# A change to a kernel

A Trainium2 kernel in raw Bass. Each change is traced through the code before it is run; then its result is given, and at the end why.

## The inputs

From the reference program:

~~~python
D_MODEL = 1024
BATCH = 1
SEQ = 256
DEPTH = 2
DEC_BATCH = 8
DEC_SEQ = 16
PAST_LEN = 128
CHUNK = 64
N_META = 16
MIX_WIDTH = D_MODEL
ATTN_WIDTH = MIX_WIDTH // 2
POOL_WIDTH = MIX_WIDTH - ATTN_WIDTH
HEAD_DIM = 64
N_HEADS = ATTN_WIDTH // (2 * HEAD_DIM)
POOL_WINDOWS = (2, 4, 8, 16)
N_POOL_GROUPS = len(POOL_WINDOWS)
POOL_GROUP_WIDTH = POOL_WIDTH // N_POOL_GROUPS
POOL_STATE = max(POOL_WINDOWS) - 1
IN_COLS = 3 * ATTN_WIDTH + POOL_WIDTH
N_EXPERTS = 16
N_EXPERT_GROUPS = 4
EXPERTS_PER_GROUP = N_EXPERTS // N_EXPERT_GROUPS
TOP_K = 2
D_EXPERT = D_MODEL // 2
Q_BLOCK = 128
ALPHA = (2 * DEPTH) ** 0.25
BETA = (8 * DEPTH) ** -0.25
LN_EPS = 1e-5
kernel_name = 'hybrid_stream_diffattn_pool_grouped_moe'
_drawn_inputs = setup_inputs
def setup_inputs(seed: int = 0) -> dict:
    key = jax.random.key(seed)
    ks = jax.random.split(key, 24)
    f32 = jnp.float32
    def nrm(k, shape, scale):
        return jax.random.normal(k, shape, f32) * scale
    v_col_scale = jnp.ones((IN_COLS,), f32).at[2 * ATTN_WIDTH:3 * ATTN_WIDTH].set(BETA)
    return {
        'x_prompt': nrm(ks[0], (BATCH, SEQ, D_MODEL), 1.0),
        'x_sample': nrm(ks[1], (DEC_BATCH, DEC_SEQ, D_MODEL), 1.0),
        'cache_k': nrm(ks[2], (DEPTH, DEC_BATCH, PAST_LEN, N_HEADS, 2 * HEAD_DIM), 1.0),
        'cache_v': nrm(ks[3], (DEPTH, DEC_BATCH, PAST_LEN, N_HEADS, 2 * HEAD_DIM), BETA),
        'state_pool': nrm(ks[4], (DEPTH, DEC_BATCH, POOL_STATE, POOL_WIDTH), 1.0),
        'meta_tokens': nrm(ks[5], (N_META, D_MODEL), 1.0),
        'ln_in_g': 1.0 + nrm(ks[6], (D_MODEL,), 0.05),
        'ln_in_b': nrm(ks[7], (D_MODEL,), 0.02),
        'w_in': nrm(ks[8], (DEPTH, D_MODEL, IN_COLS), D_MODEL ** -0.5) * v_col_scale,
        'lambda_qk': nrm(ks[9], (DEPTH, 4, HEAD_DIM), 0.1),
        'subln_w': 1.0 + nrm(ks[10], (DEPTH, 2 * HEAD_DIM), 0.05),
        'w_pool': nrm(ks[11], (DEPTH, N_POOL_GROUPS, POOL_GROUP_WIDTH, POOL_GROUP_WIDTH), POOL_GROUP_WIDTH ** -0.5),
        'pool_scale': 1.0 + nrm(ks[12], (DEPTH, POOL_WIDTH), 0.1),
        'w_out': nrm(ks[13], (DEPTH, MIX_WIDTH, D_MODEL), MIX_WIDTH ** -0.5 * BETA),
        'ln1_g': 1.0 + nrm(ks[14], (DEPTH, D_MODEL), 0.05),
        'ln1_b': nrm(ks[15], (DEPTH, D_MODEL), 0.02),
        'router_w': nrm(ks[16], (D_MODEL, N_EXPERTS), D_MODEL ** -0.5),
        'router_b': nrm(ks[17], (N_EXPERTS,), 0.01),
        'w_gate': nrm(ks[18], (DEPTH, N_EXPERTS, D_MODEL, D_EXPERT), D_MODEL ** -0.5),
        'w_up': nrm(ks[19], (DEPTH, N_EXPERTS, D_MODEL, D_EXPERT), D_MODEL ** -0.5),
        'w_down': nrm(ks[20], (DEPTH, N_EXPERTS, D_EXPERT, D_MODEL), D_EXPERT ** -0.5 * BETA),
        'ln2_g': 1.0 + nrm(ks[21], (DEPTH, D_MODEL), 0.05),
        'ln2_b': nrm(ks[22], (DEPTH, D_MODEL), 0.02),
    }
def setup_inputs(seed=0):
    import zlib
    import numpy as np
    out = dict(_drawn_inputs(seed))
    spreads = {}
    factors = {}
    for name, (base, spread) in spreads.items():
        noise = np.random.default_rng([zlib.crc32(name.encode()), seed]).standard_normal(out[name].shape)
        drawn = base * np.exp(spread * noise) if base else spread * noise
        out[name] = __import__('jax').numpy.asarray(drawn.astype(out[name].dtype))
    for name, factor in factors.items():
        out[name] = (out[name] * factor).astype(out[name].dtype)
    return out
~~~

## The kernel

This version passes the check below. Parts that the changes do not touch are left out, as marked.

~~~python
from contextlib import ExitStack
import numpy as np
import concourse.bass as bass
from concourse import mybir
F32 = mybir.dt.float32
F32R = mybir.dt.float32r
I32 = mybir.dt.int32
U32 = mybir.dt.uint32
ALU = mybir.AluOpType
ACT = mybir.ActivationFunctionType
X = mybir.AxisListType.X
DEPTH, D, NMETA, SEQ, DB, DS, PAST = 2, 1024, 16, 256, 8, 16, 128
P = 128
KT = D // P
# ... lines 15 to 17 left out
WIDE = NTOK + 2
TC = [16, 144, 272, 0]
TN = [128, 128, 128, 16]
# ... lines 21 to 127 left out
def program(nc, t, o):
    ctx = ExitStack()
    with ctx:
# ... lines 131 to 137 left out
        def sem(name):
            return ctx.enter_context(nc.semaphore(name))
        PS = ctx.enter_context(nc.psum_tensor("PS", [P, 8, 512], F32))
        ring = sb("ring", [P, SLOTS, CH])
        H = sb("H", [P, 4, D])
        FT = sb("FT", [P, KT, WIDE])
        QK = sb("QK", [P, 2 * HEADS * NTOK])
        CT = sb("CT", [P, C_END - 0])
        M = sb("M", [P, 7216])
# ... lines 147 to 204 left out
        xg = [M[:, 1024 * i:1024 * i + 1024] for i in range(2)]
# ... lines 206 to 212 left out
        FTlo = rounded("FTlo", "FT", 0, KT * WIDE)[:, :].rearrange("p (k n) -> p k n", k=KT)
        diag = [N[:, 1536 + 128 * i:1664 + 128 * i] for i in range(4)]
        wo_hi = [rounded(f"wo_hi{i}", "ring", s * CH, CH)[:, :].rearrange("p (k n) -> p k n", k=KT)
                 for i, s in enumerate((1, 4))]
        XOq = rounded("XOq", "QK", 0, 2 * NTOK)[:, :].rearrange("p (k n) -> p k n", k=2)
        XOhi = rounded("XOhi", "FT", 0, KT * WIDE)[:, :].rearrange("p (k n) -> p k n", k=KT)
        OTlo = rounded("OTlo", "M", 2048, HEADS * NTOK)[:, :].rearrange("p (k n) -> p k n", k=HEADS)
        D4lo = rounded("D4lo", "DD", 0, 4 * NTOK)[:, :].rearrange("p (k n) -> p k n", k=4)
        h_hi, h_lo = rounded("h_hi", "M", 6656, 512), rounded("h_lo", "DD", 1024, 512)
        h_hi_end, h_lo_end = rounded("h_hi_end", "M", 2048, 512), rounded("h_lo_end", "M", 2560, 512)
        ob = [M[:, 4096 + 1024 * i:5120 + 1024 * i] for i in range(2)]
        hid = M[:, 6144:6656]
        gb = M[:, 3648:5696].rearrange("p (k n) -> p k n", k=2)
        gb_two = M[:, 0:2048].rearrange("p (k n) -> p k n", k=2)
        END = DEPTH - 1
        seat_gate = N[:, 400:416]
        at_two = N[:, 416:432].rearrange("p (t k e) -> p t k e", t=4, k=2)
        at_end = N[:, 432:440].rearrange("p (t e) -> p t e", t=4)
        spread = rounded("spread", "N", 440, 2 * NTOK)[:, :].rearrange("p (e n) -> p e n", e=2)
        seat_end = [N[:, 1300 + 512 * e:1812 + 512 * e].rearrange("p (t s) -> p t s", t=4) for e in range(2)]
        ob_hi = [rounded(f"ob_hi{i}", "M", 4096 + 1024 * i, 1024) for i in range(2)]
        ob_lo = [x_hi[1], x_lo[1]]
        zeros = H[64:P, 3, :]
        SUM_BANKS = [5, 2, 0, 5]
        TURN_BANKS = [(4, 7), (2, 3), (5, 6), (1, 1)]
        square_rows = M[:, 2048:3072]
        lq = N[:, 2048:2560].rearrange("p (l n) -> p l n", l=DEPTH)
        Z1 = [N[:, 2816 + 1024 * i:3840 + 1024 * i] for i in range(2)]
        Z2 = [N[:, 1024 * i:1024 * i + 1024] for i in range(2)]
        gained1 = Z1
        gained_rows = [N[:, 2816 + 1024 * i:3840 + 1024 * i] for i in range(2)]
        xs = nc.dram_tensor("xs", (NTOK, D), F32, kind="Internal").ap()
        ys = [nc.dram_tensor(f"ys{l}", (2 * NTOK, D), F32, kind="Internal").ap() for l in range(DEPTH)]
        us = nc.dram_tensor("us", (DEPTH, DB, DS, AW), F32, kind="Internal").ap()
        landed = [sem(f"slot_landed{s}") for s in range(SLOTS)]
        x_in = [sem(f"x_in{j}") for j in range(4)]
        early_in, consts_in, lq_in, gb_in = sem("early_in"), sem("consts_in"), sem("lq_in"), sem("gb_in")
        ck_in, cv_in = sem("ck_in"), sem("cv_in")
        state_in, wpool_in = sem("state_in"), sem("wpool_in")
        lam_sum, lam_exp, lam_done, qz_zero = sem("lam_sum"), sem("lam_exp"), sem("lam_done"), sem("qz_zero")
        dve_step, pool_step, act_step = sem("dve_step"), sem("pool_step"), sem("act_step")
        ln_var, ln_rstd, z_done, h_done = sem("ln_var"), sem("ln_rstd"), sem("z_done"), sem("h_done")
        hx_ps, hx_dve, hx_act = sem("hx_ps"), sem("hx_dve"), sem("hx_act")
        k_turned, k_kept = sem("k_turned"), sem("k_kept")
        rw_gained, rw_in = sem("rw_gained"), sem("rw_in")
        ft_hi, wp_hi_done, wp_lo_done = sem("ft_hi"), sem("wp_hi_done"), sem("wp_lo_done")
        ft_lo = [sem(f"ft_lo{l}") for l in range(DEPTH)]
        proj_ps, proj_sb, qz_done = sem("proj_ps"), sem("proj_sb"), sem("qz_done")
        task_ps, task_act, task_dve = sem("task_ps"), sem("task_act"), sem("task_dve")
# ... lines 262 to 273 left out
        xg_in = [sem(f"xg_in{i}") for i in range(2)]
        xg_zero = sem("xg_zero")
        xt_ps, xt_hi, xt_lo = sem("xt_ps"), sem("xt_hi"), sem("xt_lo")
        up_hi, up_lo, up_used = sem("up_hi"), sem("up_lo"), sem("up_used")
        down_hi, down_lo, down_used = sem("down_hi"), sem("down_lo"), sem("down_used")
        silu_done, hid_done = sem("silu_done"), sem("hid_done")
        ht_ps, ht_hi, ht_lo, o_sb = sem("ht_ps"), sem("ht_hi"), sem("ht_lo"), sem("o_sb")
        scat = [sem(f"scattered{i}") for i in range(2)]
        round_closed = sem("round_closed")
        h_scaled, mean_done = sem("h_scaled"), sem("mean_done")
        zeros_set, ys_zero = sem("zeros_set"), sem("ys_zero")
        share_ps, share_in = sem("share_ps"), sem("share_in")
        end_hi, h_turned, first_kept = sem("end_hi"), sem("h_turned"), sem("first_kept")
        half_end, end_lo = sem("half_end"), sem("end_lo")
        y_in = [sem(f"y_in{i}") for i in range(4)]
        comb = sem("combined")
        y_out = sem("y_out")
        rank_moved = sem("rank_moved")
        last_mean = sem("last_mean")
        seat0_done, shared = sem("seat0_done"), sem("shared")
        xt_half_ps, xt_half_hi, xt_half_lo = sem("xt_half_ps"), sem("xt_half_hi"), sem("xt_half_lo")
# ... lines 295 to 300 stand in the diff
        sum_kept, rest_in, ys_again = ([sem(f"{what}{l}") for l in range(DEPTH)]
                                       for what in ("sum_kept", "rest_in", "ys_again"))
        block = ctx.enter_context(nc.Block())
        OUT_SLOT = (0, 2)
        DENSE = [2, 1, 2, 1, 0, 0]
        def dense_use(s, l, rb):
            return DENSE[s] * l + PAIRS * rb
        def round_use(s, l, rb, r):
            return DENSE[s] * (l + 1) + PAIRS * (rb + r)
        def w_chunk(m):
            h, c = m // 4, m % 4
            lo = w_lo[:, h * CH:(h + 1) * CH]
            return (a.rearrange("p (k n) -> p k n", k=KT)[:, :, c * P:(c + 1) * P] for a in (ring[:, h, :], lo))
        def first_column(l, m):
            return NMETA if m % 4 == Q_ and l + 1 == DEPTH else 0
        def wp(n):
            return wp_hi[n % 4][:, :].rearrange("p (k e) -> p k e", k=KT)
        def quarter(s, j):
            c = s * CH + j * SUB
            return ring[:, s, j * SUB:(j + 1) * SUB], w_lo[:, c:c + SUB]
        def wo(half, quarter):
# ... lines 322 to 348 left out
        def order(q):
            return (0, 1, 3, 2) if q == 0 else tuple(tiles_of((q - 1) // 2))
# ... lines 351 to 357 left out
        LN2 = [2, 4]
        TURNED = [0, 4, 8, 8]
        DVE_TURNS = 4
        def sum_count(l, n):
            return sum(len(order(LN2[m])) for m in range(l)) + n + 1
        def scattered_count(l, r, seated):
            return 16 * (PAIRS * r - l - (0 if seated else 1))
        def result_rows(l, k, j):
            return ys[l][NTOK * k + P * j:NTOK * k + P * j + TN[j], :]
# ... lines 367 to 377 left out
        def _(sp):
            def load(s, view):
                n = view.shape[-1]
                sp.dma_start(ring[:, s, :].rearrange("p (k n) -> p k n", n=n), view).then_inc(landed[s], 16)
# ... lines 382 to 385 left out
            def load_up(l, e, s, E, dense):
                for n, (w, was) in enumerate((("w_gate", dense[0]), ("w_up", dense[1]))):
                    if was is None:
                        sp.wait_ge(up_used, 8 * E - 12 + 4 * n)
                    else:
                        sp.wait_ge(*was)
                    load(s + n, expert_pairs(t[w], l, e))
            def load_down(l, e, s, E, was):
                if was is None:
                    sp.wait_ge(down_used, 4 * E - 4)
                else:
                    sp.wait_ge(*was)
                load(s, expert(t["w_down"], l, e))
            def round_(l, E0, first_round):
                d = [(proj_ps, 16 * l + 1 + max(POS[4 * h + c] for c in range(4))) for h in range(HEADS)]
                projected = (op_ps, 4 * l + len(tiles_of(l)))
                if first_round:
                    sp.wait_ge(*d[3])
                    load(3, expert_pairs(t["w_gate"], l, 1))
                    load_down(l, 0, 5, E0, (proj_ps, 16 * (l + 1)))
                    load_up(l, 0, 0, E0, [projected] * 2)
                    sp.wait_ge(*projected)
                    load(4, expert_pairs(t["w_up"], l, 1))
                    sp.wait_ge(xg_in[1], 16 * (PAIRS * rb + 1))
                    load_down(l, 1, 2, E0 + 1, projected)
                    load_up(l, 2, 0, E0 + 2, [None] * 2)
                else:
                    load_up(l, 0, 0, E0, [None] * 2)
                    load_up(l, 1, 3, E0 + 1, [None] * 2)
                    load_down(l, 0, 5, E0, None)
                    load_up(l, 2, 0, E0 + 2, [None] * 2)
                    load_down(l, 1, 2, E0 + 1, None)
                load_up(l, 3, 3, E0 + 3, [None] * 2)
                load_down(l, 2, 5, E0 + 2, None)
                with sp.Fori(2, PAIRS) as i:
                    e = 2 * i
                    load_up(l, e, 0, E0 + e, [None] * 2)
                    load_down(l, e - 1, 2, E0 + e - 1, None)
                    load_up(l, e + 1, 3, E0 + e + 1, [None] * 2)
                    load_down(l, e, 5, E0 + e, None)
            def load_in(l, s, more, rb):
                if l > 0:
                    last = [(up_used, 128 * more + 116), (up_used, 128 * more + 120), (down_used, 64 * rb),
                            (up_used, 128 * more + 124)]
                    sp.wait_ge(*last[s])
                load(s, t["w_in"][l, :, s * 512:(s + 1) * 512].rearrange("(k p) n -> p k n", p=P))
            rb = 0
            sp.dma_start(H[:, 0, :], t["x_prompt"][0, 0:P, :]).then_inc(x_in[0], 16)
            sp.dma_start(H[:, 1, :], t["x_prompt"][0, P:2 * P, :]).then_inc(x_in[1], 16)
            sp.dma_start(H[0:NMETA, 3, :], t["meta_tokens"]).then_inc(x_in[3], 16)
            sp.dma_start(H[:, 2, :], t["x_sample"].rearrange("b t n -> (b t) n")).then_inc(x_in[2], 16)
            for l in range(DEPTH):
                if l > 0:
                    for j in range(4):
                        sp.wait_ge(y_in[j], 32 * l)
                for s in (1, 3, 2) if l > 0 else range(4):
                    load_in(l, s, more if l > 0 else 0, rb)
                    if l == 0 and s == 0:
                        for k, row in ((0, t["ln_in_g"]), (1, t["ln_in_b"])):
                            sp.dma_start(gb[:, k, :], row.partition_broadcast(P)).then_inc(gb_in, 16)
                        sp.dma_start(lq.rearrange("p l n -> p (l n)"),
                                     t["lambda_qk"].rearrange("l i d -> (l i d)").partition_broadcast(P)
                                     ).then_inc(lq_in, 16)
                        sp.dma_start(CT[:, C_EARLY:C_END], t["table"][:, C_EARLY:C_END]).then_inc(consts_in, 16)
                for half, s in enumerate(OUT_SLOT):
                    sp.wait_ge(proj_ps, 16 * l + 1 + max(POS[4 * s + c] for c in range(4)))
                    load(s, t["w_out"][l, :, 512 * half:512 * half + 512].rearrange("(k p) n -> p k n", p=P))
                    if l == 0:
                        if half == 0:
                            sp.wait_ge(zeros_set, 1)
                        sp.dma_start(ys[half][0:768, :].rearrange("(a p) n -> p a n", p=64),
# ... lines 457 to 462 stand in the diff
                with sp.If(more > 0):
                    with sp.Fori(1, R) as r:
                        load_down(l, NE - 1, 2, 16 * (rb + r) - 1, None)
                        round_(l, 16 * (rb + r), False)
                rb = rb + R
                if l + 1 < DEPTH:
                    load_in(l + 1, 0, more, rb)
                load_down(l, NE - 1, 2, 16 * rb - 1, None)
                sp.wait_ge(xt_ps, 16 * rb)
                for k, row in ((0, t["ln2_g"][l]), (1, t["ln2_b"][l])):
                    sp.dma_start(gb_two[:, k, :], row.partition_broadcast(P)).then_inc(gb_in, 16)
            for j in tiles_of(DEPTH - 1):
                dst = o["y_prompt"][0, P * j:P * (j + 1), :] if j < 2 else o["y_sample"].rearrange("b t n -> (b t) n")
                if j < 2:
                    sp.wait_ge(h_done, ln_count(LN2[-1], j))
                    sp.dma_start(dst, H[:, j, :]).then_inc(y_out, 16)
                    continue
                for half in range(2):
                    sp.wait_ge(h_done, ln_count(LN2[-1], j) + half)
                    sp.dma_start(dst[:, 512 * half:512 * (half + 1)], H[:, j, 512 * half:512 * (half + 1)]
                                 ).then_inc(y_out, 16)
            sp.wait_ge(y_out, 64)
        @block.tensor
        def _(pe):
# ... lines 487 to 503 left out
            def turn_sum(l, n):
# ... lines 505 to 509 left out
                for ks in (range(DVE_TURNS), range(DVE_TURNS, KT)):
                    for k in ks:
                        bank, at = turned_at(q, n, k)
                        mm = pe.transpose(PS[:, bank, at:at + TN[j]], H[0:TN[j], j, k * P:(k + 1) * P],
                                          ident[0:TN[j], 0:TN[j]])
                    mm.then_inc(hx_ps, 1)
            def turn_h(l, n):
                j = order(LN2[l])[n]
# ... lines 518 to 521 left out
                for k in range(KT):
                    at = turn_at(n, k)
                    mm = pe.matmul(PS[:, TURN_BANKS[n][k // 4], at:at + TN[j]], H[0:TN[j], j, k * P:(k + 1) * P],
                                   diag[n][0:TN[j], 0:TN[j]], start=True, stop=True)
                mm.then_inc(h_turned, 1)
            def logits(l, n):
# ... lines 528 to 532 left out
                for k in range(KT):
                    mm = pe.matmul(PS[0:TN[j], 4, 0:NE], FT[:, k, TC[j]:TC[j] + TN[j]], rwg[:, k, :], start=(k == 0),
# ... lines 535 to 704 left out
            def av(l, i):
# ... lines 706 to 719 left out
                else:
# ... lines 721 to 727 left out
                    pe.sem_inc(cv_used, 1)
# ... lines 729 to 830 left out
            def first_x(l, n):
# ... lines 832 to 835 left out
                for k in range(KT):
                    mm = pe.matmul(PS[:, 2 + k // 4, k % 4 * P:(k % 4 + 1) * P], H[0:TN[j], j, k * P:(k + 1) * P],
# ... lines 838 to 851 left out
            def route(l):
# ... lines 853 to 870 left out
                first_x(l, last).then_inc(xt_ps, 1)
# ... lines 872 to 874 left out
            def moe_round(l, rb, r, seated):
                def turn_x(i, par):
# ... lines 877 to 881 left out
                    for k in range(KT):
                        mm = pe.transpose(PS[:, 2 + k // 4, k % 4 * P:(k % 4 + 1) * P],
                                          xg[par][:, k * P:(k + 1) * P], ident)
                    mm.then_inc(xt_ps, 1)
# ... lines 886 to 949 left out
                def down_end(E, bank):
# ... lines 951 to 962 left out
                    pe.sem_inc(down_used, 2)
# ... lines 964 to 970 left out
                def end_sum(n, e):
                    j = order(LN2[l])[n]
# ... lines 973 to 981 left out
                def end_sums():
# ... lines 983 to 990 left out
                    for n in range(2, len(order(LN2[l]))):
# ... lines 992 to 1076 left out
        def _(dve):
# ... lines 1078 to 1086 left out
            def ln_front(q, j):
                n = TN[j]
                st = stats[0:n, j, :]
                for half in range(2):
                    c = did(dve.bn_stats(st[:, 6 * half:6 * half + 6], H[0:n, j, half * 512:(half + 1) * 512]))
                after(c)
                then(dve.bn_aggr(st[:, 12:14], st[:, 0:12]))
                dve.tensor_scalar(st[:, 14:15], st[:, 13:14], EPS, None, ALU.add).then_inc(ln_var, 1)
            def ln_z(n):
# ... lines 1096 to 1101 left out
                dve.tensor_scalar(Z2[n % 2][0:rows], H[0:rows, j, :], st[:, 12:13], st[:, 15:16], ALU.subtract,
                                  ALU.mult).then_inc(z_done, 1)
            def ln_h_gain(q, n, out):
# ... lines 1105 to 1107 left out
                return did(dve.scalar_tensor_tensor(out, H[0:TN[j], j, :], stats[0:TN[j], j, 12:13],
                                                    gb[0:TN[j], 0, :], ALU.subtract, ALU.mult))
            def ln_h_shift(q, n, src, gained_at):
                j = order(q)[n]
                after(gained_at)
                dve.scalar_tensor_tensor(H[0:TN[j], j, :], src, stats[0:TN[j], j, 15:16], gb[0:TN[j], 1, :], ALU.mult,
                                         ALU.add).then_inc(h_done, 1)
            def turned_h(n):
# ... lines 1116 to 1119 left out
                for k in range(DVE_TURNS):
                    c = C_LN + k
                    bank, at = turned_at(0, n, k)
                    last = dve.tensor_scalar(FT[:, k, TC[j]:TC[j] + TN[j]], PS[:, bank, at:at + TN[j]],
                                             CT[:, c:c + 1], CT[:, c + KT:c + KT + 1], ALU.mult, ALU.add)
                last.then_inc(hx_dve, 1)
            def turned_sum(q, n):
# ... lines 1127 to 1129 left out
                dve.tensor_copy(FT[:, 0:DVE_TURNS, TC[j]:TC[j] + TN[j]],
                                PS[:, bank, :].rearrange("p (k n) -> p k n", k=DVE_TURNS)[:, :, 0:TN[j]]
                                ).then_inc(hx_dve, 1)
            def router_gained(l):
# ... lines 1134 to 1138 left out
                for k, x in enumerate((rwg, rwb)):
                    last = did(dve.tensor_reduce(rw_sum[:, k, :], x[:, :, :].rearrange("p k e -> p e k"), X, ALU.add))
                after(last)
                dve.sem_inc(rw_gained, 1)
# ... lines 1143 to 1150 left out
            def ft_rest(q, n):
# ... lines 1152 to 1154 left out
                dve.tensor_tensor(FTlo[:, :, c], FT[:, :, c], FThi[:, :, c].bitcast(F32), ALU.subtract
# ... lines 1156 to 1164 left out
            def front(l, i):
# ... lines 1166 to 1171 left out
                if kind == "meta":
                    xm = x[0:NMETA].rearrange("p m n -> p (m n)")[:, 0:128].rearrange("p (g n) -> p g n", g=8)
                    mx = small[0:NMETA, 48:56]
                    then(dve.tensor_tensor(xm.rearrange("p (m h) n -> p m (h n)", m=2), PS[0:NMETA, 2:4, 0:64],
                                           CT[0:NMETA, C_DM:C_DM + 128].rearrange("p (m n) -> p m n", m=2), ALU.add))
# ... lines 1177 to 1181 left out
                then(dve.scalar_tensor_tensor(x[:, :, 0:n], CT[:, col:col + n].unsqueeze(1).broadcast_to([P, 2, n]),
                                              SLOPES[h] / SCALE, PS[:, 2:4, 0:n], ALU.mult, ALU.add))
                then(dve.tensor_reduce(sm[:, 0:2], x[:, :, 0:n], X, ALU.max))
                dve.tensor_scalar(sm[:, 2:4], sm[:, 0:2], -SCALE, None, ALU.mult).then_inc(score_max, 1)
            def back(l, i):
# ... lines 1187 to 1192 left out
                if kind == "meta":
                    xm = x[0:NMETA].rearrange("p m n -> p (m n)")[:, 0:128].rearrange("p (g n) -> p g n", g=8)
                    s = small[0:NMETA, 56:64]
                    then(dve.tensor_reduce(s, xm, X, ALU.add))
# ... lines 1197 to 1201 left out
                    w_read[i] = did(dve.tensor_tensor(
                        Wt[0:NMETA, 0:64].rearrange("p (h n) -> p h n", h=HEADS), xm[:, 0:4, :], xm[:, 4:8, :],
                        ALU.add))
                else:
# ... lines 1206 to 1210 left out
                    w_read[i] = did(dve.scalar_tensor_tensor(Wt[:, 0:n], x[:, 1, 0:n], sm[:, 8:9], Wt[:, 0:n],
                                                             ALU.mult, ALU.add))
                after(w_read[i])
                dve.sem_inc(w_done, 1)
# ... lines 1215 to 1232 left out
            def o_scale(l, i):
                dve.wait_ge(rs_done, BASE[l] + i + 1)
                if UNITS[l][i][0] == "meta":
# ... lines 1236 to 1240 left out
                    dve.sem_inc(task_dve, 1)
                    dve.sem_inc(o_scaled, 1)
# ... lines 1243 to 1253 left out
            def choose(l, n, offset_at, placed_at, between=None):
# ... lines 1255 to 1268 left out
                then(dve.scalar_tensor_tensor(sel[p], e, rcp[p, 0:1], rb_[p], ALU.mult, ALU.add))
                s4 = sel[p].rearrange("p (g e) -> p g e", g=NG)
                c = did(dve.tensor_tensor(pairs6[p, :, 0:3], s4[:, :, 0:3], s4[:, :, 1:4], ALU.add))
                c = did(dve.tensor_tensor(pairs6[p, :, 3:5], s4[:, :, 0:2], s4[:, :, 2:4], ALU.add))
                c = did(dve.tensor_tensor(pairs6[p, :, 5:6], s4[:, :, 0:1], s4[:, :, 3:4], ALU.add))
# ... lines 1274 to 1280 left out
                then(dve.tensor_tensor(t0[p].rearrange("p (g e) -> p g e", g=NG), s4,
                                       pen[p].unsqueeze(2).broadcast_to([TN[j], NG, EPG]), ALU.add))
# ... lines 1283 to 1286 left out
                dve.tensor_tensor(mask[p, j, :], oh[p, j, 0, :], oh[p, j, 1, :], ALU.add).then_inc(mask_done, 1)
# ... lines 1288 to 1299 left out
            def seat(l, n):
# ... lines 1301 to 1309 left out
                dve.sem_inc(rank_read, 1)
                placed_at = did(dve.tensor_reduce(place[p, j, :], wide2[p], X, ALU.add))
                if n + 1 == len(order(LN1[l])):
                    made_hot(l, n, placed_at)
                    then(dve.tensor_tensor(counts[p], rank, mask[p, j, :], ALU.add))
                return placed_at
            def index(rb, r, bank):
                dve.wait_ge(idx_ps, rb + r + 1)
                dve.tensor_scalar(idx[:, :, :], PS[:, bank, 0:2 * NE].rearrange("p (k e) -> p k e", k=2), FAR, None,
                                  ALU.add).then_inc(idx_ready, 1)
                return dve.tensor_copy(seat_gate, PS[:, bank, 2 * NE:3 * NE])
            def last_share(l, partial):
                dve.wait_ge(share_ps, l + 1)
                after(partial)
                dve.tensor_tensor(seat_gate, seat_gate, PS[:, 5, 0:NE], ALU.add).then_inc(share_in, 1)
            def count_rounds(l):
# ... lines 1326 to 1329 left out
                then(dve.tensor_reduce(many[0:1, 3:4], many[0:1, 0:3], X, ALU.add))
# ... lines 1331 to 1345 left out
            def moe_round(l, rb, r, seated):
# ... lines 1347 to 1395 left out
                def last_rest(half):
# ... lines 1397 to 1400 left out
                    if half == 1:
                        dve.wait_ge(end_lo, 2 * l + 2)
                        dve.sem_inc(o_sb, 1)
                def end_places():
# ... lines 1405 to 1410 left out
                    for p, T in groups:
                        c = did(dve.tensor_tensor(at_end[p, T], at_two[p, T, 0, :], at_two[p, T, 1, :], ALU.add))
# ... lines 1413 to 1468 left out
                    split_up(0, 0, 0, range(3))
                    turned(0, 0)
                pair(0, True, False)
                with dve.Fori(1, PAIRS - 1) as i:
                    pair(i, False, False)
                pair(PAIRS - 1, False, True)
                if seated:
                    dve.wait_ge(routed, l + 1)
                    more = dve.value_load(more_rounds[0:1, 0:1], min_val=0, max_val=3)
                hid_turned(PAIRS - 1, 1, (h_hi_end, h_lo_end))
                if seated:
                    split_down(PAIRS - 1, 1, range(4))
                    first_rest()
                    last_rest(0)
                    last_rest(1)
                    return more
                else:
                    split_down(PAIRS - 1, 1, range(2))
                    result(PAIRS - 1, 0)
                    split_down(PAIRS - 1, 1, range(2, 4))
            def sum_added(l, n, accum_out):
                j = order(LN2[l])[n]
                bank = SUM_BANKS[n]
                dve.wait_ge(sum_ps, sum_count(l, n))
                dve.wait_ge(y_in[j], 32 * (l + 1))
                h = H[0:TN[j], j, :].rearrange("p (b n) -> p b n", b=2)
                return dve.scalar_tensor_tensor(h, PS[0:TN[j], bank:bank + 2, :], 1.0, h, ALU.mult,
                                                ALU.add, accum_out=accum_out)
            def mean_taken(l, n):
                j = order(LN2[l])[n]
                st = stats[0:TN[j], j, :]
                c = did(sum_added(l, n, st[:, 12:13]))
                after(c)
                dve.sem_inc(first_kept if n == 0 else comb, 1)
                dve.tensor_scalar(st[:, 13:14], st[:, 12:13], -1.0 / D, None, ALU.mult).then_inc(mean_done, 1)
            def gained_here(l, n):
                j = order(LN2[l])[n]
                p = slice(0, TN[j])
                if n == 0:
                    dve.wait_ge(gb_in, 32 * (LN2[l] + 1))
                dve.wait_ge(mean_done, sum_count(l, n))
                dve.wait_ge(ln_var, ln_count(LN2[l], n))
                dve.scalar_tensor_tensor(H[p, j, :], H[p, j, :], stats[p, j, 13:14], gb_two[p, 0, :], ALU.add,
                                         ALU.mult).then_inc(h_gained, 1)
            def bias_rest(l):
                b = C_LN + 16 * LN2[l] + KT
                dve.wait_ge(bias_hi, 1)
                dve.tensor_tensor(FTlo[:, :, NTOK:WIDE], CT[:, b:b + KT].unsqueeze(2).broadcast_to([P, KT, 2]),
                                  FThi[:, :, NTOK:WIDE].bitcast(F32), ALU.subtract).then_inc(ft_lo[l + 1], 1)
            def rows_finished(l):
                dve.wait_ge(h_turned, 4)
                dve.wait_ge(ln_rstd, ln_count(LN2[l], 3))
                for n, j in enumerate(tiles_of(l + 1)):
                    dve.scalar_tensor_tensor(H[:, j, :], H[:, j, :], stats[:, j, 15:16], gb_two[:, 1, :], ALU.mult,
                                             ALU.add).then_inc(h_done, 2 if n == 2 else 1)
            def gained(l, n):
                j = order(LN2[l])[n]
                p = slice(0, TN[j])
                if n == 0:
                    dve.wait_ge(gb_in, 32 * (LN2[l] + 1))
                dve.wait_ge(mean_done, sum_count(l, n))
                return did(dve.scalar_tensor_tensor(gained_rows[n % 2][p], H[p, j, :], stats[p, j, 13:14],
                                                    gb_two[p, 0, :], ALU.add, ALU.mult))
            def shifted(l, n, c, parts=(slice(0, D),)):
                j = order(LN2[l])[n]
                p = slice(0, TN[j])
                after(c)
                dve.wait_ge(ln_rstd, ln_count(LN2[l], n))
                for d in parts:
                    dve.scalar_tensor_tensor(H[p, j, d], gained_rows[n % 2][p, d], stats[p, j, 15:16],
                                             gb_two[p, 1, d], ALU.mult, ALU.add).then_inc(h_done, 1)
            def turned_rest(l, n):
                j = order(LN2[l])[n]
# ... lines 1542 to 1548 left out
            def other_rounds(l, rb, R):
                for n in range(len(tiles_of(l))):
                    sum_added(l, n, None).then_inc(sum_kept[l], 1)
                    if n == 0:
                        dve.wait_ge(sum_kept[l], 1)
                        dve.sem_inc(first_kept, 1)
# ... lines 1555 to 1561 left out
            def closing(l):
                if l + 1 == DEPTH:
# ... lines 1564 to 1570 left out
                    shifted(l, 2, gain_at, (slice(0, 512), slice(512, D)))
# ... lines 1572 to 1610 left out
            for l in range(DEPTH):
                then(dve.tensor_tensor(l4[:, l, 0:4:2, :], l4[:, l, 0:4:2, :], l4[:, l, 1:4:2, :], ALU.mult))
                last = dve.tensor_reduce(lam[:, 2 + 2 * l:4 + 2 * l], l4[:, l, 0:4:2, :], X, ALU.add)
                last.then_inc(lam_sum, 1)
            for n in range(4):
                h = H[0:TN[order(0)[n]], order(0)[n], :]
# ... lines 1617 to 1621 left out
            for l in range(DEPTH):
                then(dve.tensor_tensor(lam[:, l:l + 1], lam[:, 3 + 2 * l:4 + 2 * l], lam[:, 2 + 2 * l:3 + 2 * l],
                                       ALU.subtract))
                then(dve.tensor_scalar(lam[:, l:l + 1], lam[:, l:l + 1], -LAM_INIT[l], None, ALU.add))
# ... lines 1626 to 1628 left out
            for l in range(DEPTH):
# ... lines 1630 to 1653 left out
                for n, j in enumerate(tiles):
# ... lines 1655 to 1659 left out
                    c = did(dve.scalar_tensor_tensor(H[0:rows, j, :], H[0:rows, j, :], ALPHA,
                                                     PS[0:rows, b:b + 2, :].rearrange("p k n -> p (k n)"), ALU.mult,
                                                     ALU.add, accum_out=st[:, 13:14] if last else None))
                    after(c)
                    dve.sem_inc(res_done, 1)
                    if last:
                        dve.tensor_scalar(st[:, 12:13], st[:, 13:14], 1.0 / D, None, ALU.mult).then_inc(last_mean, 1)
# ... lines 1667 to 1704 left out
        def _(act):
# ... lines 1706 to 1714 left out
            def load_cv(l, h):
                if h > 0:
                    act.wait_ge(cv_used, HEADS * l + h)
                elif l > 0:
                    act.wait_ge(h_done, ln_count(LN2[l - 1], 3))
                act.dma_start(M[:, 1024:2048], t["cache_v"][l, h]).then_inc(cv_in, 16)
            def turned_sum(q, n):
# ... lines 1722 to 1724 left out
                act.activation(FT[:, DVE_TURNS:KT, TC[j]:TC[j] + TN[j]],
                               PS[:, bank, :].rearrange("p (k n) -> p k n", k=KT - DVE_TURNS)[:, :, 0:TN[j]], ACT.Copy
                               ).then_inc(hx_act, 1)
            def turned_h(n):
                j = order(0)[n]
                act.wait_ge(hx_ps, 2 * n + 2)
                for k in range(DVE_TURNS, KT):
                    c = C_LN + k
                    bank, at = turned_at(0, n, k)
                    last = act.activation(FT[:, k, TC[j]:TC[j] + TN[j]], PS[:, bank, at:at + TN[j]],
                                          ACT.Identity, bias=CT[:, c + KT:c + KT + 1], scale=CT[:, c:c + 1])
                last.then_inc(hx_act, 1)
            def ft_split(q, n):
# ... lines 1738 to 1741 left out
                act.activation(FThi[:, :, c], FT[:, :, c], ACT.Copy).then_inc(ft_hi, 1)
# ... lines 1743 to 1750 left out
            def squared_rows(l, n):
                j = order(LN2[l])[n]
                p = slice(0, TN[j])
                act.wait_ge(mean_done, sum_count(l, n))
                if n >= 1:
                    act.wait_ge(ln_var, ln_count(LN2[l], n - 1))
                act.activation(square_rows[p], H[p, j, :], ACT.Square, bias=stats[p, j, 13:14], accum_out=stats[p, j, 14:15]).then_inc(ln_var, 1)
            def squared_last(l, j):
                p = slice(0, TN[j])
                act.wait_ge(last_mean, l + 1)
                act.activation(square_rows[p], H[p, j, :], ACT.Square, scale=-1.0, bias=stats[p, j, 12:13],
                               accum_out=stats[p, j, 14:15]).then_inc(ln_var, 1)
            def diagonal(l, n):
                j = order(LN2[l])[n]
                p = slice(0, TN[j])
                act.wait_ge(ln_rstd, ln_count(LN2[l], n))
                act.activation(diag[n][p, 0:TN[j]], ident[p, 0:TN[j]], ACT.Copy, scale=stats[p, j, 15:16]
                               ).then_inc(diag_done, 1)
            def bias_rounded(l):
                b = C_LN + 16 * LN2[l] + KT
                act.activation(FThi[:, :, NTOK:WIDE], CT[:, b:b + KT].unsqueeze(2).broadcast_to([P, KT, 2]), ACT.Copy
                               ).then_inc(bias_hi, 1)
            def turned_hi(l, n):
                j = order(LN2[l])[n]
# ... lines 1775 to 1831 left out
            def u_rows(l, g):
# ... lines 1833 to 1835 left out
                else:
                    act.wait_ge(h_done, ln_count(LN2[l - 1], 3) if l else ln_count(0, 3))
# ... lines 1838 to 1902 left out
            def moe_round(l, rb, r, seated):
                E0 = 16 * (rb + r)
                def turned(i, par):
                    E = E0 + 2 * i + par
                    act.wait_ge(xt_ps, E + 1)
                    act.activation(x_hi[par][:, :].rearrange("p (b n) -> p b n", b=2), PS[:, 2:4, :], ACT.Copy
                                   ).then_inc(xt_hi, 1)
                def turned_half(half):
                    if half == 0:
                        act.wait_ge(xt_half_ps, l + 1)
                    else:
                        act.wait_ge(xt_ps, E0 + 1)
# ... lines 1915 to 1917 left out
                def split_up(i, par, n, js):
                    E = E0 + 2 * i + par
                    for j in js:
# ... lines 1921 to 1926 left out
                        elif par == 1:
                            act.wait_ge(up_used, 8 * E0 + 4 + j + 1)
                        act.activation(w_hi[j][:, :], quarter(3 * par + n, j)[0], ACT.Copy).then_inc(up_hi, 1)
                def split_down(i, par, js, last=False):
                    E = E0 + 2 * i + par
# ... lines 1932 to 1940 left out
                def silu(i, par):
                    E = E0 + 2 * i + par
                    act.wait_ge(up_used, 8 * E + 4)
                    act.activation(hid, PS[:, 0, :], ACT.Silu).then_inc(silu_done, 1)
                def hid_turned(i, par, hi=h_hi):
                    E = E0 + 2 * i + par
                    act.wait_ge(ht_ps, E + 1)
                    act.activation(hi[:, :], PS[:, 4, :], ACT.Copy).then_inc(ht_hi, 1)
                def result(i, par, bank=5):
                    E = E0 + 2 * i + par
# ... lines 1951 to 1957 left out
                def first_rounded():
                    act.wait_ge(down_used, 4 * (E0 + NE - 2) + 4)
# ... lines 1960 to 2025 left out
                else:
                    act.wait_ge(o_sb, E0 + NE - 1)
# ... lines 2028 to 2171 left out
        def _(pool):
# ... lines 2173 to 2175 left out
                ins.then_inc(pool_step, 1)
                pool.wait_ge(pool_step, steps[0])
            half = CT[:, C_HALF:C_HALF + 1]
            def ln_power(q, n):
                p = slice(0, TN[order(q)[n]])
                j = order(q)[n]
                pool.wait_ge(ln_var, ln_count(q, n))
                if q in LN1 and n + 1 == len(order(q)):
                    then(pool.tensor_scalar(stats[p, j, 14:15], stats[p, j, 14:15], 1.0 / D, EPS, ALU.mult, ALU.add))
                pool.tensor_tensor(stats[p, j, 15:16], stats[p, j, 14:15], half[p, 0:1], ALU.pow
                                   ).then_inc(ln_rstd, 1)
            def h_prepared(l):
                for j in tiles_of(l):
                    h = H[0:TN[j], j, :]
                    last = pool.tensor_scalar(h, h, ALPHA, 0.0, ALU.mult, ALU.add)
                last.then_inc(h_scaled, 1)
            def row_power(l, n):
                j = order(LN2[l])[n]
                st = stats[0:TN[j], j, :]
                pool.wait_ge(ln_var, ln_count(LN2[l], n))
                then(pool.tensor_scalar(st[:, 14:15], st[:, 14:15], 1.0 / D, EPS, ALU.mult, ALU.add))
# ... lines 2197 to 2207 stand in the diff
                        pool.dma_start(H[0:TN[j], j, :], result_rows(l, k, j), accum_op=ALU.add).then_inc(rest_in[l], 16)
                    pool.wait_ge(rest_in[l], 16 * (k + 1) * len(tiles_of(l)))
            def pooling_sums(l, g):
                pool.wait_ge(proj_sb, 16 * l + POS[chunk_of(U_, g)] + 1)
                dec = ue[:, EXT:EW].rearrange("p (b n) -> p b n", b=DB)
                if 4 * l + g > 0:
                    pool.wait_ge(d4_done, 4 * l + g)
                pool.memset(ue[:, 0:STATE], 0.0)
                pool.tensor_copy(ue[:, STATE:EXT], D4[:, g, 0:NMETA + SEQ])
                if g == 0:
                    pool.wait_ge(task_act, emptied(l, TASK[l]["state", 0])[1])
                pool.tensor_copy(dec[:, :, 0:STATE], stT[:, GROUP[g], :].rearrange("p (b n) -> p b n", b=DB))
                then(pool.tensor_copy(dec[:, :, STATE:STATE + DS],
                                      D4[:, g, DEC:NTOK].rearrange("p (b n) -> p b n", b=DB)))
                src, s, lo = ue, 1, 0
                for n in range(GROUP[g] + 1):
                    dst = (wa, wb)[n % 2]
                    lo += s
                    then(pool.tensor_tensor(dst[:, lo:EW], src[:, lo:EW], src[:, lo - s:EW - s], ALU.add))
                    src, s = dst, 2 * s
            def pooling_means(l, g):
# ... lines 2229 to 2233 left out
                then(pool.tensor_scalar(win[:, STATE:EW], win[:, STATE:EW], 1.0 / WINDOWS[w], 0.0, ALU.mult, ALU.add))
# ... lines 2235 to 2243 left out
            def rms_power(l, i):
# ... lines 2245 to 2247 left out
                then(pool.tensor_scalar(rs[p, c], ssq[p, c], EPS, 0.0, ALU.add, ALU.add))
# ... lines 2249 to 2251 left out
            def gather(e):
                pool.indirect_dma_start(xg[e % 2], None, xs, bass.IndirectOffsetOnAxis(ap=idx[:, 0, e:e + 1], axis=0),
                                        bounds_check=last_row, oob_is_err=False).then_inc(xg_in[e % 2], 16)
            def share(l, n):
# ... lines 2256 to 2260 left out
                for m in (8, 4, 2):
                    then(pool.tensor_tensor(wide_p[p, :, 0:m], wide_p[p, :, 0:m], wide_p[p, :, m:2 * m],
                                            ALU.add))
                then(pool.tensor_tensor(pick_p[p], wide_p[p, :, 0], wide_p[p, :, 1], ALU.add))
                then(pool.tensor_tensor(psum_p[p], pick_p[p, 0:1], pick_p[p, 1:2], ALU.add))
# ... lines 2266 to 2270 left out
            def rows_out(l, n):
                j = order(LN1[l])[n]
                pool.wait_ge(h_done, ln_count(LN1[l], n))
                pool.dma_start(xs[P * j:P * j + TN[j], :], H[0:TN[j], j, :]).then_inc(xs_out, 16)
            def moe_round(l, rb, r, first):
                E0 = 16 * (rb + r)
                pool.wait_ge(idx_ready, rb + r + 1)
                pool.sem_inc(pool_past_wait, 1)
# ... lines 2279 to 2281 left out
                for e in (2, 3):
                    if e == 3 or not first:
                        pool.wait_ge(xt_ps, E0 + e - 1)
                        pool.sem_inc(pool_past_wait, 1)
                    gather(e)
                    if e == 2 and first:
                        share(l, len(order(LN1[l])) - 1)
                if first:
                    h_prepared(l)
                    pool.wait_ge(ys_zero, 64)
                for e in range(NE):
                    if e + 4 < NE:
                        pool.wait_ge(xt_ps, E0 + e + 3)
                        pool.sem_inc(pool_past_wait, 1)
                        gather(e + 4)
                    if first and e + 2 >= NE:
                        continue
                    pool.wait_ge(o_sb, E0 + e + 1)
                    pool.sem_inc(pool_past_wait, 1)
                    pool.indirect_dma_start(ys[l], bass.IndirectOffsetOnAxis(ap=idx[:, 1, e:e + 1], axis=0), ob[e % 2],
                                            None, bounds_check=last_result, oob_is_err=False
                                            ).then_inc(scat[e % 2], 16)
                for par in range(2):
# ... lines 2305 to 2310 stand in the diff
            pool.wait_ge(early_in, 16)
            for j in range(4):
                ln_power(0, j)
            pool.wait_ge(consts_in, 16)
            rb = 0
            for l in range(DEPTH):
                pooling_sums(l, 0)
                pooling_means(l, 0)
                rms_power(l, 0)
                for g in range(1, 3):
                    pooling_sums(l, g)
                    rms_power(l, 3 * g - 2)
                    pooling_means(l, g)
                    rms_power(l, 3 * g - 1)
                    rms_power(l, 3 * g)
                pooling_sums(l, 3)
                xo_rest(l, "heads01")
                rms_power(l, 7)
                pooling_means(l, 3)
                xo_rest(l, "pool0")
                xo_rest(l, "pool1")
# ... lines 2332 to 2346 left out
                    if n == 0:
                        if l == 0:
                            xo_rest(l, "meta")
                        pool.wait_ge(cv_used, HEADS * (l + 1))
                        pool.memset(M[:, 0:2048], 0.0).then_inc(xg_zero, 1)
                    if n >= 1:
                        if n + 1 < len(tiles):
                            share(l, n - 1)
                        rows_out(l, n - 1)
                rows_out(l, len(tiles) - 1)
                share(l, len(tiles) - 2)
                pool.wait_ge(xg_zero, l + 1)
                pool.wait_ge(xs_out, 64 * l + 16 * len(tiles_of(l)))
                moe_round(l, rb, 0, True)
                pool.wait_ge(routed, l + 1)
                more = pool.value_load(more_rounds[0:1, 0:1], min_val=0, max_val=3)
                R = more + 1
                done = steps[0]
                with pool.If(more < 1):
                    for n in range(len(tiles_of(l))):
                        row_power(l, n)
                steps[0] = done
                with pool.Else():
                    for j in tiles_of(l):
                        pool.wait_ge(y_in[j], 32 * (l + 1))
                    pool.dma_start(ys[l][0:768, :].rearrange("(a p) n -> p a n", p=64),
                                   zeros.unsqueeze(1).broadcast_to([64, 12, D])).then_inc(ys_again[l], 16)
                    pool.dma_start(ys[l][768:2 * NTOK, :], zeros[0:32]).then_inc(ys_again[l], 16)
                    pool.wait_ge(ys_again[l], 32)
                    with pool.Fori(1, R) as r:
                        moe_round(l, rb, r, False)
                    rest_added(l)
                    for n in range(len(tiles_of(l))):
                        row_power(l, n)
                rb = rb + R
_INS = ["x_prompt", "x_sample", "cache_k", "cache_v", "state_pool", "meta_tokens", "ln_in_g", "ln_in_b", "w_in",
        "lambda_qk", "w_pool", "w_out", "ln1_g", "ln1_b", "w_gate", "w_up", "w_down", "ln2_g", "ln2_b"]
_OUTS = [("y_prompt", (1, SEQ, D)), ("y_sample", (DB, DS, D)),
         ("new_k_prompt", (DEPTH, 1, NMETA + SEQ, HEADS, 2 * HD)), ("new_v_prompt", (DEPTH, 1, NMETA + SEQ, HEADS, 2 * HD)),
         ("new_pool_prompt", (DEPTH, 1, STATE, AW)),
         ("new_k_sample", (DEPTH, DB, DS, HEADS, 2 * HD)), ("new_v_sample", (DEPTH, DB, DS, HEADS, 2 * HD)),
         ("new_pool_sample", (DEPTH, DB, STATE, AW))]
def layout(inputs):
    w, ck, cv = (np.asarray(inputs[n]) for n in ("w_in", "cache_k", "cache_v"))
    w4 = w.reshape(DEPTH, D, 4, HEADS, P).transpose(0, 1, 3, 2, 4).copy()
    w4[:, :, :, U_] = w4[:, :, list(GROUP), U_].copy()
    wo = np.asarray(inputs["w_out"]).copy()
    wo[:, AW:] = wo[:, AW:].reshape(DEPTH, NG, P, D)[:, list(GROUP)].reshape(DEPTH, AW, D)
    paired = {}
# ... lines 2396 to 2423 left out
~~~

## The check

Each version is built for the chip and then run in the instruction-level simulator with its race detector on. The run must end, and the outputs must be finite and agree with the reference within bounds. A version can fail by a data race, a semaphore race, a deadlock, NaN or inf, wrong values, a read of memory that it has not written, or a refusal by the build. The simulator fills memory that was never written with NaN and refuses most reads of bytes that still belong to an earlier tile.

## Change 1, to the kernel above

~~~diff
--- before.py
+++ after.py
@@ -295,6 +295,7 @@
         pool_past_wait = sem("pool_past_wait")
         seat_end_done, spread_ps, spread_sb, sum_ps = (
             sem("seat_end_done"), sem("spread_ps"), sem("spread_sb"), sem("sum_ps"))
+        first_closed, second_in = sem("first_closed"), sem("second_in")
         h_gained, diag_done, bias_hi, shift_in = (
             sem("h_gained"), sem("diag_done"), sem("bias_hi"), sem("shift_in"))
         shift_cols = sb("shift_cols", [P, 16])
@@ -457,6 +458,8 @@
                                      zeros.unsqueeze(1).broadcast_to([64, 12, D])).then_inc(ys_zero, 16)
                         sp.dma_start(ys[half][768:2 * NTOK, :], zeros[0:32]).then_inc(ys_zero, 16)
                 round_(l, 16 * rb, True)
+                sp.wait_ge(first_closed, l + 1)
+                sp.dma_start(xg[0], result_rows(l, 1, 2)).then_inc(second_in, 16)
                 sp.wait_ge(routed, l + 1)
                 more = sp.value_load(more_rounds[0:1, 0:1], min_val=0, max_val=3)
                 R = more + 1
@@ -2197,11 +2200,15 @@
                 pool.tensor_tensor(st[:, 15:16], st[:, 14:15], half[0:TN[j], 0:1], ALU.pow).then_inc(ln_rstd, 1)
             def results_added(l):
                 pool.wait_ge(h_scaled, l + 1)
-                for k in range(2):
-                    for j in order(LN2[l]):
-                        if k == 1:
-                            pool.wait_ge(y_in[j], 32 * l + 16)
-                        pool.dma_start(H[0:TN[j], j, :], result_rows(l, k, j), accum_op=ALU.add).then_inc(y_in[j], 16)
+                for j in order(LN2[l]):
+                    if j != 2:
+                        pool.dma_start(H[0:TN[j], j, :], result_rows(l, 0, j), accum_op=ALU.add).then_inc(y_in[j], 16)
+                pool.wait_ge(second_in, 16 * (l + 1))
+                pool.tensor_tensor(H[:, 2, :], H[:, 2, :], xg[0], ALU.add).then_inc(y_in[2], 16)
+                for j in order(LN2[l]):
+                    pool.wait_ge(y_in[j], 32 * l + 16)
+                    pool.dma_start(H[0:TN[j], j, :], result_rows(l, 0 if j == 2 else 1, j), accum_op=ALU.add
+                                   ).then_inc(y_in[j], 16)
             def rest_added(l):
                 for k in range(2):
                     for j in tiles_of(l):
@@ -2305,6 +2312,8 @@
                     pool.wait_ge(scat[par], scattered_count(l, rb + r + 1, False))
                 pool.sem_inc(round_closed, 1)
                 if first:
+                    pool.wait_ge(xt_ps, E0 + 15)
+                    pool.sem_inc(first_closed, 1)
                     results_added(l)
             pool.memset(zeros, 0.0).then_inc(zeros_set, 1)
             pool.wait_ge(zeros_set, 1)
~~~

### Trace

1. The diff, hunk by hunk.
   - Hunk 1 declares two semaphores, `first_closed` and `second_in`.
   - Hunk 2, on the sync queue: after `round_(l, 16 * rb, True)`, a wait `first_closed >= l + 1`, then a DMA of `result_rows(l, 1, 2)` (128 rows by 1024, fp32) into `xg[0]`, incrementing `second_in` by 16. It stands before the `routed` wait.
   - Hunk 3, on GpSimd, in `results_added`: the k=0 accumulate DMAs now skip j=2. A `tensor_tensor` add of `xg[0]` into `H[:, 2, :]` follows, raising `y_in[2]` by 16. Then comes one accumulate DMA per tile, with k=0 for j=2 and k=1 for the rest.
   - Hunk 4, on GpSimd: in the first round, a wait `xt_ps >= E0 + 15`, a `sem_inc` of `first_closed`, then `results_added`.

2. Does the source of the new DMA hold its data? In the first round the loop scatters e = 0..13, because `if first and e + 2 >= NE: continue` skips 14 and 15. That is seven per parity. The wait asks `scattered_count(l, rb + r + 1, False)`. With l=0, rb=0, r=0 it is 16*(8*1 - 0 - 1) = 112 = 7*16, so every scatter has landed. The zero fill was waited by `pool.wait_ge(ys_zero, 64)`. `first_closed` follows these on the same engine, so the sync queue reads settled DRAM rows. For j=2, k=1 they are rows 400+256 = 656 to 783 of `ys[l]`, which fits 800.

3. Is `xg[0]` free when the DMA writes it? `xg[0]` is `M[:, 0:1024]`. Even experts use it, the last being e=14. Its turn is the fifteenth, so `xt_ps` = E0 + 15, which is what `pool.wait_ge(xt_ps, E0 + 15)` requires. The increment hangs on the final transpose of the set, and matmuls complete in program order. The earlier readers of `xg[0]` are therefore done. The gather of e=14 landed before that turn, assuming the left-out head of `turn_x` waits on `xg_in`.

4. Can the new sync-queue wait deadlock? It holds back `load_down` of expert 15. That load already waited for `down_used >= 4*15 - 4 = 56`, meaning expert 13's down products. `first_closed` needs the scatters of experts 0..13 and turn 14. Their weights (gate and up through expert 15, down through expert 14) are issued inside `round_` before the new wait: the last trip i=7 issues up for 14, down 13, up 15, down 14. On printed lines no cycle forms. The body of `pair` is left out, so its order of expert 13's result against expert 15's weight split is not visible. The unseated tail does put `split_down(PAIRS - 1, 1, range(2))` before `result(PAIRS - 1, 0)`, but that is expert 14's result, which the first round does not scatter.

5. Are the `y_in` counts right? For j other than 2: 16 from the k=0 DMA, a wait for 32l + 16, then 16 more. For j=2: 16 from the add, the same wait, then 16 from the DMA. At l=0 the total is 32 and at l=1 it is 64, matching `dve.wait_ge(y_in[j], 32 * (l + 1))`. At layer 1, `order(LN2[1])` is `tiles_of(1)`, whose listed uses include j=2. The second increment is issued only after the first is awaited, so no wait can be met by a mixture.

6. Is the add legal and ordered on GpSimd? Both operands and the output are fp32 SBUF, 128 partitions by 1024. GpSimd may not touch PSUM, and none is touched. The add follows `pool.wait_ge(h_scaled, l + 1)`, which covers the scaling writes of `H`. The accumulate DMA into `H[:, 2, :]` waits for the add's own increment. The increment of 16 by a compute instruction departs from the usual 1, but the DVE code already has `then_inc(h_done, 2 if n == 2 else 1)`, so increments other than 1 are in use. No conflict here.

7. Who writes `M[:, 0:1024]` next? `gb_two = M[:, 0:2048]...`, so `gb_two[:, 0, :]` occupies exactly the bytes of `xg[0]`. It is written by `sp.dma_start(gb_two[:, k, :], row.partition_broadcast(P)).then_inc(gb_in, 16)`, on the sync queue after the new DMA. Does anything put it after the GpSimd read of `xg[0]`?

8. The sync queue's waits between the two, at l=0 with R=1 and rb becoming 1:
   - `sp.wait_ge(routed, l + 1)` is a routing event, raised long before.
   - `load_in(1, 0, more, rb)` waits `up_used >= 116`, raised by the tensor engine.
   - `load_down(l, 15, 2, 15, None)` waits `down_used >= 56`, already implied by the scatter of expert 13.
   - `sp.wait_ge(xt_ps, 16 * rb)` is 16: turn 15, which reads `xg[1]`.

   None names `second_in`, `y_in` or `pool_step`.

9. Could one of those be reached only after the add? Turn 15 needs the gather of expert 15, which GpSimd issued in the loop at e=11, well before `first_closed`. `up_used` and `down_used` come from expert products. DVE waits on `y_in` only in `sum_added`, which follows the round, so no printed path leads from the add back into these waits. The old guard `xt_ps >= 16 * rb` covered the transposes as the final readers of `xg`; the change adds a later reader that it does not cover.

10. Does the queue itself order the two DMAs? The Trainium skill's DMA page states that two DMAs through one engine are not ordered in their writes, and that only the completion semaphore gives order. `second_in` is waited by GpSimd alone. So the new DMA and the `gb_two` DMA are two unordered writes to `M[:, 0:1024]`, and the add's read is unordered against the second write as well.

11. How likely is a real overlap at layer 0? Once the result DMA is issued, the sync queue can go straight through the remaining waits as the last experts finish, while GpSimd still waits for that DMA and then streams 1024 elements. At l=1 there is no `load_in`, so even less stands between them. With `more > 0` the sync queue goes through further loads and a later `xt_ps` count. Later gathers into `xg` are issued by GpSimd after its own add, so that path orders better, but it needs extra rounds.

12. Weighing. The counts, the source rows, the operands and the first overwrite of `xg[0]` hold. The fault is the reload of the same bytes with the `ln2_g` row while `second_in`'s write and the GpSimd read are unordered with it. It is missing from the wait graph whatever the timing, so the race detector is expected to report it first. Wrong values would only be its consequence, and a hang through unseen lines is a lesser possibility.

Verdict before the run: it fails with a data race (chance of passing: 5 in 100).

### Result

The version failed with a data race.

~~~text
RaceCondition: Single-core race (core 0)
WRITE(M) without proper synchronization with prior op WRITE(M) that updates second_in to 16, but this WRITE only waited on second_in >= 0. Both are SDMA packets (numbered per (queue, engine) ring, over the whole run, in the order their producers registered them): prior is packets on HWDGE queue of SP (qSPDynamicHW) engines 0,1,2,3,4,5,6,7,8,9,10,11,12,13,14,15 (#65 on engine 0); current is packets on HWDGE queue of SP (qSPDynamicHW) engines 0,1,2,3,4,5,6,7,8,9,10,11,12,13,14,15 (#68 on engine 0): same ring (engine 0), but no packet from #65 up to (not including) #68 carries DMB or WB, and a bi [cut]
Prior Instruction I-182 :  SP DMACopy wait:S[first_closed]>=1 out=[dt.float32@M_set:[[7216, 128], [1, 1024]]] in=[dt.float32@ys0_set+671744:[[1024, 128], [1, 1024]]] queue=qSPDynamicHW mode=Copy oob_is_err=True cce_op=AluOpType.bypass single_packet=False ant_dge_precooked=True  update:S[second_in]+=16
Current Instruction I-362 :  SP DMACopy wait:S[xt_ps]>=R[SP_tmp_351] out=[dt.float32@M_set:[[7216, 128], [1, 1024]]] in=[dt.float32@in_ln2_g_set:[[0, 128], [1, 1024]]] queue=qSPDynamicHW mode=Copy oob_is_err=True cce_op=AluOpType.bypass single_packet=False ant_dge_precooked=True  update:S[gb_in]+=16
~~~

## Trying a fix

Steps 7 to 10 hold. I-182 is the `second_in` DMA into `xg[0]`; I-362 is the `ln2_g` DMA into `gb_two`, waiting only on `xt_ps`. Before I-362 the sync queue needs `y_in[2] >= 32 * l + 16`, the add's increment, which orders both that write and its read. The message is cut.

~~~diff
--- before.py
+++ after.py
@@ -473,4 +473,5 @@
                 load_down(l, NE - 1, 2, 16 * rb - 1, None)
                 sp.wait_ge(xt_ps, 16 * rb)
+                sp.wait_ge(y_in[2], 32 * l + 16)
                 for k, row in ((0, t["ln2_g"][l]), (1, t["ln2_b"][l])):
                     sp.dma_start(gb_two[:, k, :], row.partition_broadcast(P)).then_inc(gb_in, 16)
~~~

GpSimd waits for `second_in`, adds, then raises `y_in[2]`, so write and read both precede the reload. The add needs turn 14 and scatters through expert 13, whose loads precede the new wait, so no cycle is visible. The later DMA increment of `y_in[2]` is ordered after the counted one, so the count is sound at both layers. What remains is a fault this race hid, in left-out lines or in the add's increment of 16. Chance of passing: 85 in 100.

The patched version stopped with an error in the simulator.

~~~text
RuntimeError: Attempt to update semaphore #213 y_in2 in software dma but it must start at 0 and instead its value is 16
~~~

### A second try, on top of the first

The run shows no race; a second fault has appeared. `y_in[2]`, semaphore #213, must be 0 when a software DMA first updates it, but it is 16. In `results_added` the changed loop skips the k=0 DMA of tile 2, and the `tensor_tensor` raises `y_in[2]` by 16 before any DMA uses it. GpSimd waits for that 16 and issues the accumulate DMA. Step 6 accepted the 16. This repair leaves `y_in[2]` to DMAs alone, keeping 32 per layer for its readers. `then` orders the add through `pool_step`, and tile 2's remaining rows go in two column halves of 16 each. The sync queue's count of `32 * l + 16` would then be met by a mixture of both halves, so it becomes `32 * (l + 1)`. `second_in` and the other `y_in` semaphores are raised by DMAs alone.

~~~diff
--- before.py
+++ after.py
@@ -473,5 +473,5 @@
                 load_down(l, NE - 1, 2, 16 * rb - 1, None)
                 sp.wait_ge(xt_ps, 16 * rb)
-                sp.wait_ge(y_in[2], 32 * l + 16)
+                sp.wait_ge(y_in[2], 32 * (l + 1))
                 for k, row in ((0, t["ln2_g"][l]), (1, t["ln2_b"][l])):
                     sp.dma_start(gb_two[:, k, :], row.partition_broadcast(P)).then_inc(gb_in, 16)
@@ -2206,9 +2206,13 @@
                         pool.dma_start(H[0:TN[j], j, :], result_rows(l, 0, j), accum_op=ALU.add).then_inc(y_in[j], 16)
                 pool.wait_ge(second_in, 16 * (l + 1))
-                pool.tensor_tensor(H[:, 2, :], H[:, 2, :], xg[0], ALU.add).then_inc(y_in[2], 16)
+                then(pool.tensor_tensor(H[:, 2, :], H[:, 2, :], xg[0], ALU.add))
                 for j in order(LN2[l]):
+                    if j == 2:
+                        for d in (slice(0, 512), slice(512, D)):
+                            pool.dma_start(H[:, 2, d], result_rows(l, 0, 2)[:, d], accum_op=ALU.add
+                                           ).then_inc(y_in[2], 16)
+                        continue
                     pool.wait_ge(y_in[j], 32 * l + 16)
-                    pool.dma_start(H[0:TN[j], j, :], result_rows(l, 0 if j == 2 else 1, j), accum_op=ALU.add
-                                   ).then_inc(y_in[j], 16)
+                    pool.dma_start(H[0:TN[j], j, :], result_rows(l, 1, j), accum_op=ALU.add).then_inc(y_in[j], 16)
             def rest_added(l):
                 for k in range(2):
~~~

`y_in[2]` starts at 0 and both halves bring it to `32 * (l + 1)`, the count that `sum_added` waits for. The halves touch disjoint columns, so neither must wait for the other. Both are issued after the add has finished, so the sync wait still covers its read of `xg[0]`. The new risks are a left-out reader of `y_in[2]` at half count, and the left-out head of `then`, which likely advances `steps[0]`. `share` already uses it in this round. Chance of passing: 85 in 100.

The patched version passed the check.

The run confirms that both faults are gone at the check; it was not run on a chip. The patch cures the race but adds more order than needed: `32 * (l + 1)` holds the `gb_two` loads for both accumulating halves too, though only the add reads `xg[0]`. That overlap is given up; a semaphore of the add's own would keep it. The run of the first try stopped at the refusal, so it did not by itself show the race gone; the last run does.

## Why change 1 failed

The rule is in the Trainium skill's DMA page: the writes of two DMAs on one queue are not ordered, and only a wait on a completion semaphore orders them. Before the change, the transposes that `xt_ps` counts were the last readers of `xg`, so that wait sufficed. On a chip the gain row could be overwritten, or the add could read it as results.

The race hid a second fault. The same page says to dedicate one semaphore to a DMA, which must be 0 at its first DMA use. In the kernel before the change only DMAs are shown raising `y_in[2]`.

The trace in hindsight. The verdict before the run was right, and its cause is the reported one. Steps 7, 8 and 10 decided it. The recount agrees: 16 * 7 = 112, rows 656 to 783 of 800, `up_used` 116, `down_used` 56, `xt_ps` 16.

Step 3 leaned on the left-out head of `turn_x`, and step 4 on the left-out body of `pair`. The race message names the write pair only; the unordered GpSimd read of steps 9 and 10 follows from the code.

Step 6 does not hold in its close, "No conflict here": it compared `y_in[2]` with `h_done`, which no printed DMA raises, while `y_in[2]` is raised by software DMAs. Step 5 counted the totals rightly and put the add's 16 first, but did not ask whether a software DMA may then use that semaphore. The patched version raises `y_in[2]` by DMAs alone. Its hunks were tested together, so no run shows that the larger count of the sync wait was needed.

To carry over. When a change adds a late DMA into a buffer whose bytes another view refills later, check that the refill's waits cover the new DMA's completion and its reader, not only the old readers; issuing both from one queue does not order their writes. A software DMA's semaphore must be 0 at its first DMA use, so give a compute instruction's signal a semaphore that no software DMA raises.
